# A change to a kernel

A Trainium2 kernel in raw Bass. Each change is traced through the code before it is run; then its result is given, and at the end why.

## The inputs

From the reference program:

~~~python
D_MODEL = 1024
BATCH = 1
SEQ = 1024
DEPTH = 1
PLE_DIM = 256
MIX_WIDTH = D_MODEL
POOL_WIDTH = MIX_WIDTH // 2
POOL_WINDOWS = (2, 4, 8, 16)
N_POOL_GROUPS = len(POOL_WINDOWS)
POOL_GROUP = POOL_WIDTH // N_POOL_GROUPS
HEAD_DIM = 64
ATTN_WIDTH = MIX_WIDTH - POOL_WIDTH
N_Q_HEADS = ATTN_WIDTH // HEAD_DIM
N_KV_HEADS = 2
GQA_GROUP = N_Q_HEADS // N_KV_HEADS
KV_WIDTH = N_KV_HEADS * HEAD_DIM
IN_WIDTH = POOL_WIDTH + ATTN_WIDTH + 2 * KV_WIDTH
WINDOW = 128
BLOCK = 128
D_FF = 4 * D_MODEL
LN_EPS = 1e-5
DEEPNORM_ALPHA = (2 * DEPTH) ** 0.25
DEEPNORM_BETA = (8 * DEPTH) ** -0.25
NEG_INF = -1e30
CHUNK = 64
N_PREV_CHUNKS = 8
BAND = (N_PREV_CHUNKS + 1) * CHUNK
H_A = 8
H_B = 8
W_A = H_A * HEAD_DIM
W_B = H_B * HEAD_DIM
W_MIX = W_A + W_B
W_IN = 3 * W_MIX
REL_CLIP = 128
SB_BLOCK = 128
D_FF_2 = 2816
CONV_WIDTH = 3
N_MOD = 6
EPS = 1e-6
_drawn_inputs = setup_inputs
def setup_inputs(seed=0):
    out = dict(first_inputs(seed))
    for name, value in second_inputs(seed + 1).items():
        if name != "x":
            out[name + "_2"] = value
    return out
def setup_inputs(seed=0):
    import zlib
    import numpy as np
    out = dict(_drawn_inputs(seed))
    spreads = {}
    factors = {'attn_sinks': 8.0, 'ln1_b': 2.676, 'b_ple_gate': 8.0, 'conv_b_2': 5.569}
    for name, (base, spread) in spreads.items():
        noise = np.random.default_rng([zlib.crc32(name.encode()), seed]).standard_normal(out[name].shape)
        drawn = base * np.exp(spread * noise) if base else spread * noise
        out[name] = __import__('jax').numpy.asarray(drawn.astype(out[name].dtype))
    for name, factor in factors.items():
        out[name] = (out[name] * factor).astype(out[name].dtype)
    return out
~~~

## The kernel

This version passes the check below. Parts that the changes do not touch are left out, as marked.

~~~python
import concourse.bass as bass
from concourse import mybir
from contextlib import ExitStack
F32 = mybir.dt.float32
F32R = mybir.dt.float32r
I32 = mybir.dt.int32
ALU = mybir.AluOpType
ACT = mybir.ActivationFunctionType
ds = bass.ds
P = 128
D = 1024
S = 1024
KT = D // P
RT = S // P
HB = 512
# ... lines 16 to 24 left out
SEGMENTS = [
    ("in", 1, ["S"] * 6 + ["D"] * 4),
    ("out", 1, ["M"] * 4 + ["MM"] * 4),
    ("ffa", 1, ["S"] * 3),
    ("ff", 7, ["M"] * 4 + ["S"] * 4),
    ("ffb", 1, ["M"] * 4 + ["S"]),
# ... lines 31 to 37 stand in the diff
    ("upb", 1, ["M"] * 4 + ["S"] * 5),
]
def stream_table():
    table, unit, tile, chunk, loads = {}, 0, 0, 0, [0, 0]
    for name, n, units in SEGMENTS:
        rows, at = [], list(loads)
# ... lines 44 to 50 stand in the diff
        per = [at[0] - loads[0], at[1] - loads[1]]
        table[name] = dict(n=n, rows=rows, unit=unit, tile=tile, chunk=chunk, per=per,
                           tiles=t, units=len(units))
        unit += n * len(units)
        tile += n * t
        chunk += n * ((sum(u[0] == "M" for u in units) + 3) // 4)
        loads = [loads[0] + n * per[0], loads[1] + n * per[1]]
    return table
SEG = stream_table()
class Chain:
    def __init__(self, eng, sem):
        self.eng, self.sem, self.base, self.n, self.at = eng, sem, 0, 0, None
    def enter(self, i, per, first=0):
        self.base += self.n - first * per
        self.at, self.per, self.n = i, per, 0
    def leave(self, times):
        assert self.n == self.per, (self.n, self.per)
        self.base, self.at, self.n = self.base + times * self.per, None, 0
    def link(self, ins):
        ins.then_inc(self.sem, 1)
        self.n += 1
        if self.at is None:
            self.eng.wait_ge(self.sem, self.base + self.n)
        else:
            self.eng.wait_ge(self.sem, self.at * self.per + (self.base + self.n))
def build(nc, x, p, w_in, w_pool, pool_scale, attn_sinks, w_out, ln1_g, ln1_b, w_ff1, w_ff2,
# ... lines 77 to 80 left out
    w_ada, w_in2, w_out2, w_up, w_down = w_ada_2[0], w_in_2[0], w_out_2[0], w_up_2[0], w_down_2[0]
    out = out[0]
    ctx = ExitStack()
    with ctx:
        ctx.enter_context(nc.allow_non_contiguous_dma("per-feature vectors go to partitions"))
        def sem(name):
            return ctx.enter_context(nc.semaphore(name))
# ... lines 88 to 92 left out
        def place(name, shape, dt, at):
            return nc.alloc_sbuf_tensor_at(name, shape, dt, offset=at)
        KB = 1024
        R_T = region(64 * KB)
        R_A = region(32 * KB)
        R_H = region(32 * KB)
        R_M = region(32 * KB)
        R_S = region(20 * KB)
        R_W = region(10 * KB)
        R_B = region(26 * KB + 64)
# ... lines 103 to 107 left out
        actT_hi = place("actT_hi", [P, KT, S], F32R, R_T)
        actT_lo = place("actT_lo", [P, KT, S], F32R, R_T + 32 * KB)
        acc = place("acc", [P, RT, D], F32, R_A)
# ... lines 111 to 115 left out
        rows3 = place("rows3", [P, RT, D], F32, R_M)
# ... lines 117 to 136 left out
        raw = place("raw", [P, 2, 10 * P], F32, R_W)
        evac = place("evac", [P, 2, S], F32, R_B)
        turned_f = place("turned_f", [P, 4, HB], F32, R_B)
        row_a = place("row_a", [P, D], F32, R_B + 8 * KB)
        row_b = place("row_b", [P, D], F32, R_B + 12 * KB)
        gate_s = place("gate_s", [P, 2, S], F32, R_B)
        ple_s = place("ple_s", [P, S], F32, R_B + 8 * KB)
        gprod = place("gprod", [P, S], F32, R_B + 12 * KB)
        h_last = place("h_last", [P, S], F32, R_B + 16 * KB)
        sq_cols = place("sq_cols", [P, S], F32, R_B + 20 * KB)
        xT = place("xT", [P, KT, S], F32, R_M)
# ... lines 148 to 150 left out
        mod_T = place("mod_T", [P, 4, HB], F32, R_H + 16 * KB)
        sq_sum = place("sq_sum", [P, S], F32, R_H + 24 * KB)
        rdiag = place("rdiag", [P, RT, P], F32, R_H + 28 * KB)
# ... lines 154 to 160 stand in the diff
        row_g = place("row_g", [P, D], F32, R_B + 16 * KB)
        bias1 = place("bias1", [P, 2, 2 * P], F32, R_B + 24 * KB)
        sums = place("sums", [P, 2, S], F32, R_B + 8 * KB)
        d_hi = place("d_hi", [P, S], F32R, R_B + 16 * KB)
        d_lo = place("d_lo", [P, S], F32R, R_B + 20 * KB)
        pT1_hi = place("pT1_hi", [P, RT * 2 * P], F32R, R_B + 8 * KB)
        pT1_lo = place("pT1_lo", [P, RT * 2 * P], F32R, R_B + 16 * KB)
# ... lines 168 to 170 left out
        prob2 = place("prob2", [P, 2, NA], F32, R_B)
        pT2_hi = place("pT2_hi", [P, 2, NA], F32R, R_B + 5 * KB)
        pT2_lo = place("pT2_lo", [P, 2, NA], F32R, R_B + 10 * KB)
        bias2 = [place(f"bias2{b}", [P, 2, NA], F32, R_B + (15 + 5 * b) * KB) for b in range(2)]
        stick = place("stick", [P, 3, HB], F32, R_B)
        tail = place("tail", [P, 2, S + 4], F32, R_B + 6 * KB)
        keep = place("keep", [P, 2, HB], F32, R_B + 14368)
        wt = place("wt", [P, 2, 2, HB], F32R, R_B + 18464)
        mix_gate = place("mix_gate", [P, D], F32, R_A + 28 * KB)
        oa_junk = place("oa_junk", [P, HB], F32, R_A + 28 * KB)
        sq_b = [place(f"sq_b{n}", [P, 2 * P], F32, R_S + (5 * n + 4) * KB) for n in range(4)]
        sq_pair = place("sq_pair", [P, 2 * P], F32, R_W + 4 * KB)
        w0_hi = place("w0_hi", [P, 4, D], F32R, R_T + 16 * KB)
# ... lines 184 to 190 stand in the diff
        ident = small("ident", [P, P])
        passed = small("passed", [P, HB])
        quarter = (place("quarter_a", [P, 2, P], F32, R_W + 9 * KB), small("quarter_b", [P, 2, P]))
# ... lines 194 to 200 left out
        gab = small("gab", [P, 8])
        cw = small("cw", [P, 3, 44])
        cb = small("cb", [P, 44])
        rsq_a = small("rsq_a", [P, 8])
        rsq_b = small("rsq_b", [P, 8])
# ... lines 206 to 216 left out
        rms = small("rms", [P, 16])
# ... lines 218 to 221 left out
        eps = small("eps", [P, 2])
# ... lines 223 to 225 left out
        pd = ctx.enter_context(nc.psum_tensor("pd", [P, 2, 2 * HB], F32))
        pt = ctx.enter_context(nc.psum_tensor("pt", [P, 4, HB], F32))
        x_mid = nc.dram_tensor("x_mid", [S, D], F32).ap()
# ... lines 229 to 232 left out
        raw_in = [sem("raw_in0"), sem("raw_in1")]
        split_hi = sem("split_hi")
        w_ready = sem("w_ready")
# ... lines 236 to 239 left out
        m_free = sem("m_free")
        tp_done = sem("tp_done")
        tp_hi = sem("tp_hi")
# ... lines 243 to 246 left out
        o_rows = sem("o_rows")
        jb_done = sem("jb_done")
        jb_hi = sem("jb_hi")
        jb_lo = sem("jb_lo")
# ... lines 251 to 256 stand in the diff
        consts = sem("consts")
        gsetup = sem("gsetup")
        vecs = sem("vecs")
# ... lines 260 to 322 left out
        mix_gate_in = sem("mix_gate_in")
# ... lines 324 to 338 left out
        b_pv = sem("b_pv")
        c0_done = sem("c0_done")
        c0_free = sem("c0_free")
# ... lines 342 to 348 stand in the diff
        m2_row = sem("m2_row")
        fin_rdy = sem("fin_rdy")
        stored = [sem("stored0"), sem("stored1")]
        def row_base(name):
            return {"h1": 0, "h2": 8}[name]
        TILE = {n: SEG[n]["tile"] for n in SEG}
        CH = {n: SEG[n]["chunk"] for n in SEG}
        UN = {n: SEG[n]["unit"] for n in SEG}
        T_FF, T_UP = TILE["ffa"], TILE["upa"]
        NC2 = SEG["up"]["n"]
# ... lines 359 to 422 left out
        PLAN_A = pair_plan()
# ... lines 424 to 445 left out
        def unit_of(name, i, c):
            seg = SEG[name]
            u, slot, load, t = seg["rows"][c]
            def val(per, base):
                return base if i is None else i * per + base
            if u == "M":
                j = sum(r_[0] == "M" for r_ in seg["rows"][:c])
                hi, lo = mv_hi[:, j % 4, :], mv_lo[:, j % 4, :]
                free = (m_rows, val(8, 8 * CH[name])) if j == 0 else None
                if name == "out2":
                    hi, lo = (w0_hi[:, j, :], w0_lo[:, j, :]) if j < 4 else (w1_hi[:, j - 4, :], w1_lo[:, j - 4, :])
                    free = (c0_done, 16) if j >= 4 else None
            else:
                T = TILE[name] + t
                nk = 10 if name == "gate" else 8
                hi = st_hi[:, T % 2, 0:nk, :].rearrange("p k n -> p (k n)")
                lo = st_lo[:, T % 2, 0:nk, :].rearrange("p k n -> p (k n)")
                free = (tile_done, val(seg["tiles"], T - 1))
                if (name, c) == ("in2a", 1):
                    hi, lo = (w_[:, :, :].rearrange("p k n -> p (k n)") for w_ in (wq_hi, wq_lo))
# ... lines 466 to 471 stand in the diff
            landed = SEG["in2a"]["rows"][u % 6][2] + u // 6 * 48
            return hi, lo, raw[:, slot, 0:D], (raw_in[slot], landed), UN["in2a"] + u + 1
        def next_unit(q, e):
# ... lines 475 to 480 left out
        def _(sp):
# ... lines 482 to 489 left out
            def room(name, i, c):
                g = UN[name] + c
                if i is None:
                    if g >= 2:
                        sp.wait_ge(w_ready, g - 1)
                else:
                    sp.wait_ge(w_ready, i * SEG[name]["units"] + (g - 1))
            for c, (u, slot, _, _) in enumerate(SEG["in"]["rows"]):
                room("in", None, c)
                if c < 2:
                    for r in range(4 * c, 4 * c + 4):
                        sp.dma_start(acc[:, r, :], x[r * P:(r + 1) * P, :]).then_inc(x_in[c], 16)
                if c < 6:
                    col = c * P if c < 4 else 1024 + (c - 4) * P
                    sp.dma_start(raw_k(slot, 0, 8), w_in_t[:, :, col:col + P]).then_inc(raw_in[slot], 16)
                else:
                    for hh in range(2):
                        col = 512 + 64 * (c - 6) + 256 * hh
                        sp.dma_start(raw_k(slot, 0, 8)[:, :, 64 * hh:64 * hh + 64],
                                     w_in_t[:, :, col:col + 64]).then_inc(raw_in[slot], 16)
# ... lines 510 to 519 left out
            def out_unit(c):
                room("out", None, c)
                slot = SEG["out"]["rows"][c][1]
                if c < 4:
                    sp.dma_start(raw[:, slot, 0:D], w_out[c * P:(c + 1) * P, :]).then_inc(raw_in[slot], 16)
                else:
                    for hh in range(2):
                        at = HB + 64 * (c - 4) + 256 * hh
                        sp.dma_start(raw[64 * hh:64 * hh + 64, slot, 0:D], w_out[at:at + 64, :])\
                            .then_inc(raw_in[slot], 16)
            for c in range(6):
                out_unit(c)
            for r in range(RT):
# ... lines 533 to 536 left out
                sp.dma_start(acc[:, r, :], x[r * P:(r + 1) * P, :]).then_inc(x_back[r], 16)
            for c in range(6, 8):
                out_unit(c)
            def ff_units(name, i, i0):
                m, t = 0, 0 if name == "ffa" else 3
                for c, (u, slot, _, _) in enumerate(SEG[name]["rows"]):
                    room(name, None if isinstance(i, int) else i, c)
                    sp.sem_inc(loads, 1)
                    if u == "S":
                        sp.dma_start(raw_k(slot, 0, 8), ff1_t[:, :, ds((i * 4 + (4 * i0 + t)) * P, P)])\
                            .then_inc(raw_in[slot], 16)
                        t += 1
                    else:
                        sp.dma_start(raw[:, slot, 0:D], w_ff2[ds((i * 4 + (4 * i0 + m)) * P, P), :])\
                            .then_inc(raw_in[slot], 16)
# ... lines 552 to 562 left out
            with sp.Fori(0, SEG["gate"]["n"]) as i:
                for c, (u, slot, _, _) in enumerate(SEG["gate"]["rows"]):
                    room("gate", i, c)
                    sp.dma_start(raw_k(slot, 0, 8), gate_t[:, :, ds((i * 2 + c) * P, P)]).then_inc(raw_in[slot], 16)
                    sp.dma_start(raw_k(slot, 8, 10), ple_t[:, :, ds((i * 2 + c) * P, P)]).then_inc(raw_in[slot], 16)
            def in2_load(name, base, i, c):
                _, slot, _, _ = SEG[name]["rows"][c]
                room(name, i, c)
                at = (base + (c if name == "in2b" and (i, c // 3) != (0, 0) else c + 2) % 3 * 512) // P + c // 3
                sp.dma_start(raw_k(slot, 0, 8), in2_t[:, :, ds((i * 2 + at) * P, P)]).then_inc(raw_in[slot], 16)
            for i in range(SEG["in2a"]["n"]):
                for c in range(SEG["in2a"]["units"]):
                    if (i, c) == (0, 3):
# ... lines 576 to 580 left out
                        for r in range(RT):
                            sp.dma_start(x_mid[r * P:(r + 1) * P, :], acc[:, r, :]).then_inc(mid_out, 16)
                    in2_load("in2a", 0, i, c)
            for i in range(SEG["in2b"]["n"]):
                for c in range(SEG["in2b"]["units"]):
                    in2_load("in2b", 1536, i, c)
            for c, (u, slot, _, _) in enumerate(SEG["out2"]["rows"]):
                if c == 0:
                    sp.wait_ge(gate_out, 32)
                    sp.wait_ge(oa_sq, 8)
# ... lines 591 to 599 stand in the diff
                sp.sem_inc(loads, 1)
                at = 0 if i is None else i
                if m is None:
                    col = (at * 4 + (base + t // 2 + (t % 2) * (DFF2 // P))) * P
                    sp.dma_start(raw_k(slot, 0, 8), up_t[:, :, ds(col, P)]).then_inc(raw_in[slot], 16)
                else:
                    sp.dma_start(raw[:, slot, 0:D], w_down[ds((at * 4 + (base + m)) * P, P), :])\
                        .then_inc(raw_in[slot], 16)
# ... lines 608 to 629 left out
        def _(pool):
            def split(name, i, c):
# ... lines 632 to 637 left out
                pool.wait_ge(raw_in[slot], val(seg["per"][slot], load))
                if u == "M":
# ... lines 640 to 643 left out
                    if name == "out" and m >= 4:
                        if m == 4:
                            pool.wait_ge(pv_done, 64)
                        hi, lo = mw_hi[:, j, :], mw_lo[:, j, :]
                    else:
                        if j == 0 and ch > 0:
                            pool.wait_ge(m_rows, val(8, 8 * ch))
                        hi, lo = mv_hi[:, j, :], mv_lo[:, j, :]
                else:
                    T = TILE[name] + t
# ... lines 654 to 664 left out
                    hi = st_hi[:, at_slot, 0:size // P, :].rearrange("p k n -> p (k n)")
                    lo = st_lo[:, at_slot, 0:size // P, :].rearrange("p k n -> p (k n)")
                src = raw[:, slot, 0:size]
                nk = size // P
                pool.tensor_tensor(hi.rearrange("p (k n) -> p k n", n=P), src.rearrange("p (k n) -> p k n", n=P),
                                   ones[:, :].unsqueeze(1).to_broadcast([P, nk, P]), ALU.mult).then_inc(split_hi, 1)
                pool.wait_ge(split_hi, val(seg["units"], g + 1))
                pool.tensor_tensor(lo, src, hi.bitcast(F32), ALU.subtract).then_inc(w_ready, 1)
# ... lines 673 to 690 left out
            pool.sem_inc(base_consts, 1)
            split("in", None, 0)
            split("in", None, 1)
            pool.wait_ge(w_ready, 2)
# ... lines 695 to 703 left out
            for name in ("in", "out"):
                for c in range(2 if name == "in" else 0, SEG[name]["units"]):
# ... lines 706 to 708 left out
            pool.wait_ge(w_ready, UN["in2a"] + 2)
# ... lines 710 to 713 left out
                                   fill=0.0, base=0, pattern=[[-1, P]], channel_multiplier=1).then_inc(b_cut, 1)
            squares = [0]
            def add_quarter(d, s):
                out_, b = quarter_features(d), slice(64 * (d % 2), 64 * (d % 2) + 64)
# ... lines 718 to 723 stand in the diff
            def add_squares(n, part):
                f = out_features(1, n // 4, n % 4 // 2)[:, n % 2 * 2 * P:(n % 2 + 1) * 2 * P]
                if n < 4:
                    if part == 0:
                        squares[0] += 1
                        pool.wait_ge(o_rows, 2 * n + 2)
                        pool.tensor_tensor(sq_b[n][:, :], f, f, ALU.mult).then_inc(ob_sq, 1)
                    return
                squares[0] += 1
                if part == 0:
                    pool.wait_ge(o_rows, 2 * n + 2)
                    pool.wait_ge(ob_sq, max(2 * n - 4, 4))
                    pool.tensor_tensor(sq_pair[:, :], f, f, ALU.mult).then_inc(ob_sq, 1)
                else:
                    pool.wait_ge(ob_sq, 2 * n - 3)
                    pool.tensor_tensor(sq_b[n % 4][:, :], sq_b[n % 4][:, :], sq_pair[:, :], ALU.add).then_inc(ob_sq, 1)
            for i in range(SEG["in2a"]["n"]):
                for c in range(2 if i == 0 else 0, SEG["in2a"]["units"]):
# ... lines 742 to 750 stand in the diff
                for part in range(2):
                    d = quarter_ended(s - 7 - part)
                    if d is not None and d % 2:
                        add_squares(d // 2, part)
        @block.tensor
        def _(pe):
# ... lines 757 to 761 left out
            def transposes(name, src, kts, halves=(0, 1)):
                for half in halves:
                    for n, kt in enumerate(kts):
# ... lines 765 to 771 left out
            def turn_job(name, half, n):
                job, src = TPJ[name] + 8 * half + n, rows3 if name == "m2" else acc
                kt = block_of(name, n)
# ... lines 775 to 800 left out
            def first_tiles(name, unit, ch):
                pe.wait_ge(w_ready, unit + 2)
                pe.wait_ge(m_free, 8 * ch + 7)
                half_tile(name, 1, 0)
                pe.wait_ge(m_free, 8 * ch + 8)
# ... lines 806 to 893 left out
            def jobs2(i, q, part):
                for e, kind, half, k in part:
# ... lines 896 to 911 left out
                    bank = half if q >= 5 else 0
# ... lines 913 to 920 left out
            def jobs3(s):
                for q, e, kind, half, k in stick_jobs(s):
                    hi, lo, bank = 4 * NJ1 + NJ2 * q, 4 * NJ1 + NL2 * q, BANK3[e]
# ... lines 924 to 928 left out
                    else:
                        if k == 0:
                            if half == 0:
                                pe.wait_ge(w_ready, UN["in2a"] + 3 * q + "QKV".index(kind) + 1)
                            done = {"Q": half - 1 if q > 5 else 0, "K": 1 + half, "V": 3 + half}[kind]
# ... lines 934 to 1182 left out
            def scores2(z0):
                pair, _, qt, n = step2(z0)
# ... lines 1185 to 1224 left out
            def outputs2(z):
# ... lines 1226 to 1236 left out
                for j in range(n):
                    kt = qt - n + 1 + j
# ... lines 1239 to 1258 left out
            def scores3(z0):
                pair, _, qt, c, nt, kt0 = stick_step(z0)
# ... lines 1261 to 1303 left out
            def first_half_row(n):
                r, h = n // 2, n % 2
                if n == 0:
                    pe.wait_ge(w_ready, UN["out2"] + 4)
                    pe.wait_ge(tp_lo, TPJ["o2"] + 8)
                if n >= 2:
                    pe.wait_ge(c0_free, n - 1)
# ... lines 1311 to 1315 left out
            def beside3(s):
# ... lines 1317 to 1325 left out
                elif s == 97:
                    pe.wait_ge(c0_free, 16)
# ... lines 1328 to 1338 left out
            def second_row(r):
                row(r, 0, CH["out2"] + 1, actT_hi, actT_lo, 4, 4, (w1_hi, w1_lo))
            pe.sem_inc(m_rows, 8)
            pe.sem_inc(tile_done, 24)
            pe.wait_ge(m_free, 8 * CH["out2"] + 8)
# ... lines 1344 to 1349 stand in the diff
            pe.sem_inc(tp_done, 8)
            second_row(2)
            second_row(3)
# ... lines 1353 to 1356 left out
            def up_chunk(i, name, nh, first, last=False):
                at = 0 if i is None else i
                per = 0 if i is None else 8
                for j in range(2 if name == "ups" else 1, 2 * nh + (not last)):
                    chunk_tile(name, at, j, per, nh, first, 8 * CH[name] - 2 + j if j < 3 else None)
                ready = first + 2 * nh
                if not last:
                    pe.wait_ge(x_used, at * per + ready)
                    pe.wait_ge(w_ready, at * SEG[name]["units"] + (UN[name] + nh))
# ... lines 1366 to 1369 left out
                else:
                    def waits(r):
                        pe.wait_ge(t_free, ready - r)
                        pe.wait_ge(m_free, 8 * CH[name] + r - 1)
                        if r:
                            pe.wait_ge(x_used, ready - 2)
                            pe.wait_ge(w_ready, UN[name] + nh)
                    early_rows(0, CH[name], name, nh, waits, lambda: pe.wait_ge(x_used, ready))
# ... lines 1378 to 1385 left out
        def _(act):
# ... lines 1387 to 1394 left out
            def tp_plain(name, n, hi_of):
                for b in n:
                    job = TPJ[name] + b
                    act.wait_ge(tp_done, job + 1)
                    act.activation(hi_of(b), pt[:, job % 4, :], ACT.Copy).then_inc(tp_hi, 1)
            def tp_scaled(name, scale_of, bias_of):
                for b in range(16):
# ... lines 1402 to 1405 left out
                    kt = b % 8
                    bias = bias_of(kt) if bias_of else 0.0
                    act.activation(evac[:, 0, (b % 2) * HB:(b % 2 + 1) * HB], pt[:, job % 4, :], ACT.Identity,
                                   bias=bias, scale=scale_of(kt)).then_inc(tp_hi, 1)
            def to_actT(nk, k0=0):
                def f(b):
                    half, kt = b // nk, b % nk
# ... lines 1413 to 1422 left out
            for t in range(5):
                tile_out(0, 0, t, evac_att)
                if t:
                    act.wait_ge(pool_mm, t)
                    act.activation(ypool[:, t - 1, :], pt[:, 0:2, :].rearrange("p a b -> p (a b)"), ACT.Copy,
                                   scale=pscale[:, t - 1:t]).then_inc(pool_out, 1)
# ... lines 1429 to 1439 left out
            def stick_weight_hi(u):
                if u is not None:
                    hi, _, src, landed, _ = stick_unit(u)
# ... lines 1443 to 1446 left out
            def job_hi(i, n, kv, ends, q, q_slot=0, one=False):
                for e, kind, half in ends:
                    act.wait_ge(jb_done, i * (2 * NJ2) + (n + e + 1))
                    bank = 0 if one else BANK3[e] if q is not None and q != "alone" and q >= 5 else half
# ... lines 1451 to 1471 left out
            def exps1(g):
# ... lines 1473 to 1476 left out
                act.activation(prob1[:, g % RING, 3:n + 4], logit1[:, g % 3, 3:n + 4], ACT.Exp,
                               bias=nmx[:, s:s + 1], scale=-1.0, accum_out=den[:, s:s + 1]).then_inc(p_ready, 1)
            def scale1(g):
                n, s = step1(g)[3] * P, g % 16
                act.wait_ge(rinv1_rdy, scalings(g, True))
                act.activation(prob1[:, g % RING, 4:4 + n], prob1[:, g % RING, 4:4 + n], ACT.Copy,
                               scale=rinv[:, s:s + 1]).then_inc(scaled_by_act, 1)
# ... lines 1484 to 1521 left out
            def turned_rows(name, bs, cols):
                for b in bs:
                    job, kt = TPJ[name] + b, b % 8
# ... lines 1525 to 1530 left out
                    if b % 2:
                        act.activation(actT_hi[:, kt, b // 8 * HB:(b // 8 + 1) * HB], pt[:, job % 4, :], ACT.Identity,
                                       bias=bk, scale=gk).then_inc(tp_odd, 1)
# ... lines 1534 to 1542 left out
            def weight_hi(name, i, c):
                hi, _, src, free, landed, _ = unit_of(name, i, c)
# ... lines 1545 to 1592 left out
            def gate_weight(c):
                act.wait_ge(ple_done, c - 1)
                weight_hi("gate", c // 2, c % 2)
# ... lines 1596 to 1637 left out
            def last_root(half):
                act.wait_ge(sq_rows, half + 1)
                act.activation(rms[:, 4 * half:4 * half + 4], pd[:, 0, half * HB:half * HB + 4], ACT.Sqrt,
                               bias=eps[:, 1:2], scale=1.0 / D).then_inc(rms_rows, 1)
# ... lines 1642 to 1671 left out
            def exps2(z):
                s, n = col2(z), step2(z)[3] * P
                act.wait_ge(nm_ready, N1 + z + 1)
                act.activation(prob2[:, z % 2, 0:n], prob2[:, z % 2, 0:n], ACT.Exp, bias=nmx[:, s:s + 1],
                               scale=-1.0, accum_out=den[:, s:s + 1]).then_inc(p_ready, 1)
            def parts2(z):
# ... lines 1678 to 1681 left out
                act.activation(pT2_hi[:, z % 2, 0:n], ptT[:, 0:n], ACT.Copy).then_inc(pt_hi_s, 1)
            for z in range(N2 + 2):
                if 2 <= z < N2 + 2:
                    parts2(z - 2)
                if 1 <= z <= N2:
                    q, part = 1 + (z - 1) // 16, ended(PLAN_A[(z - 1) % 16])
# ... lines 1688 to 1692 left out
            def signs(z):
# ... lines 1694 to 1698 left out
                act.activation(keep[:, z % 2, 0:n], x, ACT.Sigmoid, scale=-1.0).then_inc(b_keep, 1)
# ... lines 1700 to 1702 left out
            def turned_hi(z):
# ... lines 1704 to 1707 left out
                act.activation(wt[:, z % 2, 0, 0:n], pt[:, 2 + z % 2, 0:n], ACT.Copy).then_inc(b_wh, 1)
            def quarter_low(d, z):
# ... lines 1710 to 1712 left out
                act.activation(quarter[d % 2][:, :, :], quarter_bank(d % 2)[:, :, 1, :], ACT.Copy).then_inc(q_low, 1)
            def quarter_move(d):
                b = slice(64 - 64 * (d % 2), P - 64 * (d % 2))
                act.wait_ge(q_added, d + 1)
                act.activation(quarter_features(d), quarter[d % 2][b, :, :], ACT.Copy).then_inc(q_moved, 1)
            def mixed_hi(b, bank=None):
                job, half, kt = TPJ["o2"] + b, b // 4 % 2, b // 8 * 4 + b % 4
                if bank is None:
                    bank = out_features(b // 8, b % 4, half)
                    if b == 8:
                        act.wait_ge(c0_done, 16)
# ... lines 1724 to 1736 stand in the diff
                        act.wait_ge(oa_sq, s - 2)
                    act.activation(oa_junk[:, :], rows2[:, s - 2, 0:HB], ACT.Square,
                                   accum_out=ssq[:, s - 2:s - 1]).then_inc(oa_sq, 1)
                if 72 <= s < 76:
                    mix_weight_hi(s - 72)
                if 75 <= s < 79:
                    for b in range(2 * (s - 75), 2 * (s - 74)):
# ... lines 1744 to 1751 stand in the diff
                if 3 <= s < NS + 3:
                    turned_hi(s - 3)
                if s < NS:
# ... lines 1755 to 1762 left out
                if d is not None:
                    quarter_low(d, s - 4)
                d = quarter_ended(s - 5)
# ... lines 1766 to 1773 stand in the diff
                    .then_inc(m2_rms, 1)
            def m2_scale(r):
                act.wait_ge(m2_rinv, r + 1)
                act.activation(rows3[:, r, :], acc[:, r, :], ACT.Copy, scale=rsq_m[:, r:r + 1]).then_inc(m2_row, 1)
            def m2_turned(bs):
                for b in bs:
                    job, kt = TPJ["m2"] + b, block_of("m2", b)
                    act.wait_ge(tp_done, job + 1)
                    act.wait_ge(tp_lo, job - 3)
                    kw = dict(bias=modT[:, 24 + kt:25 + kt], scale=modT[:, 32 + kt:33 + kt])
                    act.activation(turned_f[:, b % 4, :], pt[:, job % 4, :], ACT.Identity, **kw).then_inc(tp_hi, 1)
# ... lines 1785 to 1794 stand in the diff
                    m2_turned(range(4 * (r - 5), 4 * (r - 4)))
            m2_turned(range(8, 16))
            def up_out(i, name, nh, first, cv0, last=False):
# ... lines 1798 to 1827 left out
        def _(dve):
            ch = Chain(dve, vchain)
            link = ch.link
            def split(hi, lo, src, sem_):
                link(dve.tensor_copy(hi, src))
                dve.tensor_tensor(lo, src, hi.bitcast(F32), ALU.subtract).then_inc(sem_, 1)
# ... lines 1834 to 1836 left out
            def tp_lo_plain(name, n, hi_of, lo_of):
                for b in n:
                    job = TPJ[name] + b
                    dve.wait_ge(tp_hi, job + 1)
# ... lines 1841 to 1848 left out
            dve.tensor_tensor(c_act[:, :], c_act[:, :], c_col[:, :], ALU.mult).then_inc(ada_used, 2)
# ... lines 1850 to 1888 left out
            def stick_weight_lo(u):
                if u is not None:
                    hi, lo, src, _, n = stick_unit(u)
                    dve.wait_ge(split_hi, n)
                    dve.tensor_tensor(lo, src, hi.bitcast(F32), ALU.subtract).then_inc(w_ready, 1)
            def job_lo(i, n, kv, ends, q, q_slot=0, one=False):
                for e, kind, half in ends:
# ... lines 1896 to 1898 left out
                    bank = 0 if one else BANK3[e] if q is not None and q != "alone" and q >= 5 else half
                    src = pd[:, q_slot if kind == "Q" else 0, bank * HB:(bank + 1) * HB]
                    cols = slice(half * HB, (half + 1) * HB)
                    if kind == "Q":
                        hi, lo = kv["q"]
                        dve.scalar_tensor_tensor(out=lo[:, cols], in0=src, scalar=QSCALE, in1=hi[:, cols].bitcast(F32),
                                                 op0=ALU.mult, op1=ALU.subtract).then_inc(jb_lo, 1)
                    elif kind == "K":
                        hi, lo = kv["k"]
# ... lines 1908 to 1969 left out
            def pdr(r):
                return pd[:, (r + 1) % 2, :]
# ... lines 1972 to 2163 left out
            def top2(z):
                pair, hh, _, n = step2(z)
# ... lines 2166 to 2179 left out
            def head_out(g):
# ... lines 2181 to 2189 left out
                dve.sem_inc(o_half, 1)
# ... lines 2191 to 2197 left out
            for z in range(N2 + 4):
# ... lines 2199 to 2202 left out
                if 1 <= z <= N2:
                    q, part = 1 + (z - 1) // 16, ended(PLAN_A[(z - 1) % 16])
# ... lines 2205 to 2210 left out
            def tails(z):
# ... lines 2212 to 2223 left out
                dve.tensor_tensor(w, w, tail[:, f % 2, c1 - n + 1:c1 + 1], ALU.mult).then_inc(b_w, 1)
            def turned_lo3(z):
                n = stick_step(z)[4] * P
                dve.wait_ge(b_wh, z + 1)
                dve.tensor_tensor(wt[:, z % 2, 1, 0:n], pt[:, 2 + z % 2, 0:n], wt[:, z % 2, 0, 0:n].bitcast(F32),
                                  ALU.subtract).then_inc(b_ws, 1)
            def quarter_add(d):
                dve.wait_ge(q_low, d + 1)
                dve.tensor_tensor(quarter[d % 2][:, :, :], quarter_bank(d % 2)[:, :, 0, :], quarter[d % 2][:, :, :],
                                  ALU.add).then_inc(q_added, 1)
            def inverse_roots(out_, sums_, width):
                n = out_.shape[1]
                v, t = rsq_v[:, 0:n], rsq_t[:, 0:n]
                link(dve.tensor_scalar(v, sums_, 1.0 / width, RMS_EPS, ALU.mult, ALU.add))
                link(dve.tensor_scalar(out_.bitcast(I32), v.bitcast(I32), -0.5, 1597463007.0, ALU.mult, ALU.add))
                for _ in range(3):
                    link(dve.tensor_tensor(t, out_, out_, ALU.mult))
                    link(dve.tensor_tensor(t, t, v, ALU.mult))
                    link(dve.tensor_scalar(t, t, -0.5, 1.5, ALU.mult, ALU.add))
                    link(dve.tensor_tensor(out_, out_, t, ALU.mult))
            def mixed_lo(b, bank=None):
                job, half, kt = TPJ["o2"] + b, b // 4 % 2, b // 8 * 4 + b % 4
                if bank is None:
# ... lines 2247 to 2269 stand in the diff
                    inverse_roots(rsq_a[:, :], ssq[:, 0:8], HB)
                if 72 <= s < 76:
                    mix_weight_lo(s - 72)
                if 75 <= s < 79:
# ... lines 2274 to 2289 stand in the diff
                if 1 <= s <= NS:
                    tails(s - 1)
                if 3 <= s < NS + 3:
# ... lines 2293 to 2300 left out
                beside3(s)
                if 1 <= s <= 3 * NB + 2:
                    for q, e, kind, half in stick_ends(s - 2):
# ... lines 2304 to 2310 stand in the diff
                link(dve.tensor_tensor(gt[:, :], pdr(r), row_gate[:, :], ALU.mult))
                dve.tensor_tensor(acc[:, r, :], acc[:, r, :], gt[:, :], ALU.add).then_inc(m_free, 1)
            def second_sum(r):
# ... lines 2314 to 2325 stand in the diff
            def m2_low(bs):
                for b in bs:
                    job, kt = TPJ["m2"] + b, block_of("m2", b)
                    c = slice(b // 8 * HB, (b // 8 + 1) * HB)
                    if b % 2:
                        odd[0] += 1
                        dve.wait_ge(tp_odd, odd[0])
                        dve.tensor_tensor(actT_lo[:, kt, c], turned_f[:, b % 4, :], actT_hi[:, kt, c].bitcast(F32),
                                          ALU.subtract).then_inc(tp_lo, 1)
# ... lines 2335 to 2348 stand in the diff
                    m2_low(range(4 * (r - 6), 4 * (r - 5)))
            m2_root(RT - 1)
            m2_low(range(8, 16))
            dve.wait_ge(row_b_in, 16)
            weight_lo("upa", None, 2)
            def up_tiles(i, name, nh, first, f0, last=False):
                at = 0 if i is None else i
                per = 0 if i is None else 8
                for j in range(nh):
                    dve.wait_ge(x_used, at * per + (first + 2 * j))
                    for v in range(2):
# ... lines 2360 to 2369 left out
                        if v == 0:
                            ins.then_inc(cv_done, 1)
                            dve.wait_ge(cv_done, at * 4 + (f0 + j + 1))
                            dve.sem_inc(x_used, 1)
# ... lines 2374 to 2382 left out
                    dve.wait_ge(m_rows, at * 8 + 8 * CH[name])
# ... lines 2384 to 2386 left out
            def down_rows(i, name):
                at = 0 if i is None else i
                for r in range(RT):
                    gated_row(r, row_b, gated2, at * 8 + (8 * CH[name] + r),
                              lambda: dve.wait_ge(m_rows, at * 8 + (8 * CH[name] + r + 1)))
# ... lines 2392 to 2436 left out
~~~

## The check

Each version is built for the chip and then run in the instruction-level simulator with its race detector on. The run must end, and the outputs must be finite and agree with the reference within bounds. A version can fail by a data race, a semaphore race, a deadlock, NaN or inf, wrong values, a read of memory that it has not written, or a refusal by the build. The simulator fills memory that was never written with NaN and refuses most reads of bytes that still belong to an earlier tile.

## Change 1, to the kernel above

~~~diff
--- before.py
+++ after.py
@@ -31,7 +31,7 @@
     ("gate", 4, ["D"] * 2),
     ("in2a", 2, ["S"] * 6),
     ("in2b", 2, ["S"] * 6),
-    ("out2", 1, ["M"] * 8),
+    ("out2", 1, ["M", "M", "ML", "ML"] * 2),
     ("upa", 1, ["S"] * 3),
     ("ups", 1, ["M"] * 2 + ["S"] * 4),
     ("up", 4, ["M"] * 4 + ["S"] * 8),
@@ -44,7 +44,7 @@
         t = 0
         for c, u in enumerate(units):
             slot = (unit + c) % 2
-            at[slot] += 32 if u in ("D", "MM") else 16
+            at[slot] += 32 if u in ("D", "MM") else 0 if u == "ML" else 16
             u = u[0]
             rows.append((u, slot, at[slot], t))
             t += u != "M"
@@ -154,7 +154,6 @@
         AW = 6 * D // 8
         ada_raw = place("ada_raw", [P, 2, AW], F32, R_B + 16 * KB)
         ada_acc = place("ada_acc", [P, AW], F32, R_B + 22 * KB)
-        gated1 = place("gated1", [P, D], F32, R_B + 16 * KB)
         gated2 = place("gated2", [P, D], F32, R_B + 8 * KB)
         cv = place("cv", [P, 2, S], F32, R_B + 16 * KB)
         sq_junk = place("sq_junk", [P, D], F32, R_B + 20 * KB)
@@ -184,7 +183,8 @@
         w0_lo = place("w0_lo", [P, 4, D], F32R, R_T + 48 * KB)
         w1_hi = place("w1_hi", [P, 4, D], F32R, R_T)
         w1_lo = place("w1_lo", [P, 4, D], F32R, R_T + 32 * KB)
-        half_gated = place("half_gated", [P, 2, HB], F32, R_S)
+        late_raw = [place(f"late_raw{n}", [P, D], F32, at)
+                    for n, at in enumerate((R_M + 24 * KB, R_M + 28 * KB, R_S + 5 * KB, R_S + 10 * KB))]
         pw = place("pw", [P, 4, P], F32, R_H)
         pwr_hi = place("pwr_hi", [P, 4, P], F32R, R_H + 2 * KB)
         pwr_lo = place("pwr_lo", [P, 4, P], F32R, R_H + 4 * KB)
@@ -251,6 +251,7 @@
         loads = sem("loads")
         mid_out = sem("mid_out")
         mid_in = sem("mid_in")
+        mid_last = sem("mid_last")
         x_in = [sem("x_in0"), sem("x_in1")]
         x_back = [sem(f"x_back{r}") for r in range(RT)]
         base_consts = sem("base_consts")
@@ -342,7 +343,9 @@
         oa_sq = sem("oa_sq")
         ob_sq = sem("ob_sq")
         ob_sums = sem("ob_sums")
-        m2_sum = sem("m2_sum")
+        ob_roots = sem("ob_roots")
+        late_in = [sem(f"late_in{n}") for n in range(4)]
+        w_gated = sem("w_gated")
         m2_sq = sem("m2_sq")
         m2_rms = sem("m2_rms")
         m2_rinv = sem("m2_rinv")
@@ -466,6 +469,8 @@
                     free = None
             return (hi, lo, raw[:, slot, 0:10 * P if name == "gate" else D], free, (raw_in[slot], val(seg["per"][slot], load)),
                     val(seg["units"], UN[name] + c + 1))
+        def mix_raw(c):
+            return late_raw[c // 4 * 2 + c % 2][:, :] if c % 4 >= 2 else raw[:, SEG["out2"]["rows"][c][1], 0:D]
         def stick_unit(u):
             slot, at = (UN["in2a"] + u) % 2, (TILE["in2a"] + u + 1) % 2
             hi, lo = (w_[:, at, 0:8, :].rearrange("p k n -> p (k n)") for w_ in (st_hi, st_lo))
@@ -591,9 +596,15 @@
                     sp.dma_start(mix_gate[:, :], bass.AP(gate_rows, 0, [[0, P], [1, D]])).then_inc(mix_gate_in, 16)
                 if c == 4:
                     sp.wait_ge(b_pv, 3 * NB)
-                    sp.dma_start(rows3[:, :, :], x_mid.rearrange("(r p) n -> p r n", p=P)).then_inc(mid_in, 16)
-                room("out2", None, c)
-                sp.dma_start(raw[:, slot, 0:D], w_out2[c * P:(c + 1) * P, :]).then_inc(raw_in[slot], 16)
+                    sp.dma_start(rows3[:, 0:6, :], x_mid[0:6 * P, :].rearrange("(r p) n -> p r n", p=P))\
+                        .then_inc(mid_in, 16)
+                    sp.wait_ge(w_ready, UN["out2"] + 4)
+                    sp.dma_start(rows3[:, 6:8, :], x_mid[6 * P:S, :].rearrange("(r p) n -> p r n", p=P))\
+                        .then_inc(mid_last, 16)
+                if c % 4 < 2:
+                    room("out2", None, c)
+                sp.dma_start(mix_raw(c), w_out2[c * P:(c + 1) * P, :])\
+                    .then_inc(late_in[c // 4 * 2 + c % 2] if c % 4 >= 2 else raw_in[slot], 16)
             def up_load(name, i, c, base, t, m):
                 _, slot, _, _ = SEG[name]["rows"][c]
                 room(name, i, c)
@@ -718,6 +729,10 @@
                 pool.wait_ge(b_cut, diagonals(min(s, NS - 1)))
                 if squares[0]:
                     pool.wait_ge(ob_sq, squares[0])
+                if gated[0]:
+                    pool.wait_ge(w_gated, gated[0])
+                if s >= 94:
+                    pool.wait_ge(w_ready, UN["out2"] + min(s - 89, 8))
                 pool.wait_ge(q_moved, d + 1)
                 pool.tensor_tensor(out_, out_, quarter[d % 2][b, :, :], ALU.add).then_inc(o_rows, 1)
                 pool.wait_ge(o_rows, d + 1)
@@ -742,9 +757,31 @@
                     split("in2a", i, c)
             for c in range(5):
                 split("in2b", 0, c)
+            def gate_weight(c, part):
+                a = slice(part * HB, (part + 1) * HB)
+                if part == 0:
+                    if c == 0:
+                        pool.wait_ge(mix_gate_in, 16)
+                    if c % 4 >= 2:
+                        pool.wait_ge(late_in[c // 4 * 2 + c % 2], 16)
+                    else:
+                        pool.wait_ge(*unit_of("out2", None, c)[4])
+                pool.tensor_tensor(mix_raw(c)[:, a], mix_raw(c)[:, a], mix_gate[:, a], ALU.mult).then_inc(w_gated, 1)
+                gated[0] += 1
+            def late_low(c):
+                hi, lo, _, _, _, n = unit_of("out2", None, c)
+                pool.wait_ge(split_hi, n)
+                pool.tensor_tensor(lo, mix_raw(c), hi.bitcast(F32), ALU.subtract).then_inc(w_ready, 1)
+            gated = [0]
+            gate_at = {58: 0, 60: 1, 62: 2, 64: 3, 84: 4, 86: 5, 88: 6, 90: 7}
             for s in range(NS + 9):
                 if s < NS and stick_step(s)[3] == 0:
                     cut(s)
+                for part in range(2):
+                    if s - part in gate_at:
+                        gate_weight(gate_at[s - part], part)
+                if 94 <= s < 98:
+                    late_low(s - 90)
                 d = quarter_ended(s - 6)
                 if d is not None:
                     add_quarter(d, s)
@@ -1344,6 +1381,7 @@
             pe.wait_ge(w_ready, UN["out2"] + 8)
             pe.wait_ge(tp_lo, TPJ["o2"] + 12)
             second_row(0)
+            pe.wait_ge(ob_roots, 1)
             second_row(1)
             pe.wait_ge(o_rows, 32)
             square_sums(sq_b[2:4], (ob_sq, 28), pt[:, 0, 0:4], ob_sums)
@@ -1724,13 +1762,14 @@
                     act.wait_ge(o_rows, 8 * (b % 4) + 4 * half + 4)
                 else:
                     act.wait_ge(tp_done, job + 1)
-                act.activation(actT_hi[:, kt, half * HB:(half + 1) * HB], bank, ACT.Copy).then_inc(tp_hi, 1)
+                act.activation(actT_hi[:, kt, half * HB:(half + 1) * HB], bank, ACT.Copy,
+                               scale=gab[:, kt:kt + 1]).then_inc(tp_hi, 1)
             def mix_weight_hi(c):
-                hi, _, src, free, landed, _ = unit_of("out2", None, c)
-                act.wait_ge(*landed)
+                hi, _, _, free, _, _ = unit_of("out2", None, c)
+                act.wait_ge(w_gated, 2 * c + 2)
                 if free:
                     act.wait_ge(*free)
-                act.activation(hi, src, ACT.Copy, scale=gab[:, c:c + 1]).then_inc(split_hi, 1)
+                act.activation(hi, mix_raw(c), ACT.Copy).then_inc(split_hi, 1)
             def beside3(s):
                 if 2 <= s < 10:
                     if s > 2:
@@ -1744,8 +1783,8 @@
                         mixed_hi(b, pd[:, 0, b % 2 * HB:(b % 2 + 1) * HB])
                 if 94 <= s < 98:
                     mix_weight_hi(s - 90)
-                if 95 <= s < 99:
-                    for b in range(2 * s - 182, min(2 * s - 180, 15)):
+                if 95 <= s < 97:
+                    for b in range(2 * s - 182, 2 * s - 180):
                         mixed_hi(b)
             act.wait_ge(o_done, 8)
             for s in range(NS + 6):
@@ -1766,8 +1805,13 @@
                 if d is not None:
                     quarter_move(d)
             act.sem_inc(t_free, 24)
+            def side_root(half):
+                act.wait_ge(ob_sums, half + 1)
+                sums_ = pt[:, 0, 0:4] if half else pd[:, 0, 0:4]
+                act.activation(rms[:, 8 + 4 * half:12 + 4 * half], sums_, ACT.Sqrt, bias=eps[:, 1:2], scale=1.0 / HB)\
+                    .then_inc(ob_roots, 1)
             def m2_square(r):
-                act.wait_ge(m2_sum, r + 1)
+                act.wait_ge(m_free, 8 * (CH["out2"] + 1) + r + 1)
                 act.activation(rows3[:, r, :], acc[:, r, :], ACT.Square, accum_out=ssq[:, r:r + 1]).then_inc(m2_sq, 1)
                 act.wait_ge(m2_sq, r + 1)
                 act.activation(rms[:, r:r + 1], ssq[:, r:r + 1], ACT.Sqrt, bias=eps[:, 1:2], scale=1.0 / D)\
@@ -1785,10 +1829,14 @@
                     if b % 2:
                         act.activation(actT_hi[:, kt, b // 8 * HB:(b // 8 + 1) * HB], pt[:, job % 4, :], ACT.Identity,
                                        **kw).then_inc(tp_odd, 1)
-            mixed_hi(15)
+            side_root(0)
+            for b in range(12, 16):
+                mixed_hi(b)
             weight_hi("upa", None, 0)
             weight_hi("upa", None, 1)
             for r in range(RT):
+                if r == 3:
+                    side_root(1)
                 m2_square(r)
                 m2_scale(r)
                 if r in (5, 6):
@@ -2247,23 +2295,23 @@
                     bank = out_features(b // 8, b % 4, half)
                 c = slice(half * HB, (half + 1) * HB)
                 dve.wait_ge(tp_hi, job + 1)
-                dve.tensor_tensor(actT_lo[:, kt, c], bank, actT_hi[:, kt, c].bitcast(F32), ALU.subtract)\
+                dve.scalar_tensor_tensor(out=actT_lo[:, kt, c], in0=bank, scalar=gab[:, kt:kt + 1],
+                                         in1=actT_hi[:, kt, c].bitcast(F32), op0=ALU.mult, op1=ALU.subtract)\
                     .then_inc(tp_lo, 1)
             def mix_weight_lo(c):
-                hi, lo, src, _, _, n = unit_of("out2", None, c)
+                hi, lo, _, _, _, n = unit_of("out2", None, c)
                 dve.wait_ge(split_hi, n)
-                dve.scalar_tensor_tensor(out=lo, in0=src, scalar=gab[:, c:c + 1], in1=hi.bitcast(F32),
-                                         op0=ALU.mult, op1=ALU.subtract).then_inc(w_ready, 1)
+                dve.tensor_tensor(lo, mix_raw(c), hi.bitcast(F32), ALU.subtract).then_inc(w_ready, 1)
             def first_half_sum(n):
                 r, h = n // 2, n % 2
                 c = slice(h * HB, (h + 1) * HB)
                 dve.wait_ge(c0_done, n + 1)
                 if n == 0:
                     dve.wait_ge(mid_in, 16)
-                dve.scalar_tensor_tensor(out=half_gated[:, h, :], in0=pd[:, 0, c], scalar=rsq_a[:, r:r + 1],
-                                         in1=mix_gate[:, c], op0=ALU.mult, op1=ALU.mult).then_inc(c0_free, 1)
-                dve.wait_ge(c0_free, n + 1)
-                link(dve.tensor_tensor(rows3[:, r, c], rows3[:, r, c], half_gated[:, h, :], ALU.add))
+                if n == 12:
+                    dve.wait_ge(mid_last, 16)
+                dve.scalar_tensor_tensor(out=rows3[:, r, c], in0=pd[:, 0, c], scalar=rsq_a[:, r:r + 1],
+                                         in1=rows3[:, r, c], op0=ALU.mult, op1=ALU.add).then_inc(c0_free, 1)
             def beside3(s):
                 if s == 16:
                     dve.wait_ge(oa_sq, 8)
@@ -2274,16 +2322,12 @@
                     for b in range(2 * (s - 75), 2 * (s - 74)):
                         mixed_lo(b, pd[:, 0, b % 2 * HB:(b % 2 + 1) * HB])
                 if 79 <= s < 95:
-                    if s == 79:
-                        dve.wait_ge(mix_gate_in, 16)
                     first_half_sum(s - 79)
-                if s == 99:
-                    dve.wait_ge(ob_sums, 1)
-                    inverse_roots(rsq_b[:, 0:4], pd[:, 0, 0:4], HB)
-                if 94 <= s < 98:
-                    mix_weight_lo(s - 90)
-                if 95 <= s < 99:
-                    for b in range(2 * s - 182, min(2 * s - 180, 15)):
+                    if s == 94:
+                        dve.wait_ge(c0_free, 16)
+                        dve.sem_inc(m_free, 8)
+                if 95 <= s < 97:
+                    for b in range(2 * s - 182, 2 * s - 180):
                         mixed_lo(b)
             link(dve.memset(tail[:, :, S:S + 1], 1.0))
             for s in range(NS + 7):
@@ -2304,7 +2348,6 @@
                         if kind != "T" and half:
                             stick_weight_lo(next_unit(q, e))
             dve.sem_inc(x_used, 24)
-            dve.sem_inc(m_free, 8)
             def gated_row(r, row_gate, gt, mf, sem_wait):
                 sem_wait()
                 dve.wait_ge(m_free, mf)
@@ -2314,12 +2357,11 @@
                 done = 8 * (CH["out2"] + 1) + r
                 dve.wait_ge(m_rows, done + 1)
                 dve.wait_ge(m_free, done)
-                if r:
-                    dve.wait_ge(m2_sum, r)
-                dve.scalar_tensor_tensor(out=gated1[:, :], in0=pdr(r), scalar=rsq_b[:, r:r + 1], in1=mix_gate[:, :],
-                                         op0=ALU.mult, op1=ALU.mult).then_inc(m_free, 1)
-                dve.wait_ge(m_free, done + 1)
-                dve.tensor_tensor(acc[:, r, :], rows3[:, r, :], gated1[:, :], ALU.add).then_inc(m2_sum, 1)
+                dve.scalar_tensor_tensor(out=acc[:, r, :], in0=pdr(r), scalar=rsq_b[:, r:r + 1], in1=rows3[:, r, :],
+                                         op0=ALU.mult, op1=ALU.add).then_inc(m_free, 1)
+            def side_rows(half):
+                dve.wait_ge(ob_roots, half + 1)
+                link(dve.reciprocal(rsq_b[:, 4 * half:4 * half + 4], rms[:, 8 + 4 * half:12 + 4 * half]))
             def m2_root(r):
                 dve.wait_ge(m2_rms, r + 1)
                 dve.reciprocal(rsq_m[:, r:r + 1], rms[:, r:r + 1]).then_inc(m2_rinv, 1)
@@ -2335,14 +2377,15 @@
                     else:
                         dve.wait_ge(tp_hi, job + 1)
                         split(actT_hi[:, kt, c], actT_lo[:, kt, c], turned_f[:, b % 4, :], tp_lo)
+            side_rows(0)
+            for b in range(12, 16):
+                mixed_lo(b)
             second_sum(0)
-            mixed_lo(15)
             weight_lo("upa", None, 0)
             weight_lo("upa", None, 1)
             for r in range(1, RT):
                 if r == 4:
-                    dve.wait_ge(ob_sums, 2)
-                    inverse_roots(rsq_b[:, 4:8], pt[:, 0, 0:4], HB)
+                    side_rows(1)
                 second_sum(r)
                 m2_root(r - 1)
                 if r in (6, 7):
~~~

### Trace

1. The hunks in diff order.
   - SEGMENTS and stream_table: `out2` becomes M, M, ML, ML twice, and ML adds 0 to the `raw_in` load count.
   - Buffers: `gated1` and `half_gated` go. `late_raw` takes R_M+24K, R_M+28K, R_S+5K and R_S+10K.
   - Semaphores: `mid_last`, `ob_roots`, `late_in` and `w_gated` come, and `m2_sum` goes.
   - `mix_raw` picks a late buffer or a raw slot.
   - SP: `rows3` is loaded in two DMAs, and late units skip `room`.
   - Pool: it multiplies weights by `mix_gate`, does low parts 4..7, and `add_quarter` gains two waits.
   - PE: it waits for `ob_roots` 1 between second rows 0 and 1.
   - ACT: `gab` scales features instead of weights, blocks 12..14 move after the loop, and `side_root` is new.
   - DVE: the sums are fused with `rows3`, `m_free` += 8 moves to s=94, and `side_rows` replaces `inverse_roots` for `rsq_b`.

2. Counting. `u = u[0]` turns "ML" into "M", so tiles, chunks and the eight units keep their numbers. Each slot gets 16 for c=0/1 and 16 for c=4/5, so per slot is 32. SP increments `raw_in` only for c%4<2, twice per slot. The later `upa` loads start from that same base. Consistent.

3. Arithmetic. Before: features × (gab·w), then × rsq × mix_gate. Now: (gab·features) × (w·mix_gate), then × rsq. `gab[:, kt]` with kt = b//8*4+b%4 is the weight row block c that gab scaled before. `mixed_lo` computes bank·gab − hi, matching the scaled hi. Same value up to rounding.

4. Raw slot reuse. For c=4, SP has waited for `w_ready` UN+4, and c=0 is read by then. c=5 has room UN+4. upa 0 waits for UN+7, beyond unit 4; upa 1 waits for UN+8, beyond unit 5. These reads end in `w_ready` increments, so the slots close.

5. Who orders the in-place gating? Pool waits for `mix_gate_in` 16 and the landed semaphore (`unit_of(...)[4]` is the `raw_in` pair) and writes two halves. ACT waits for `w_gated` 2c+2: c=0 gives 2, c=3 gives 8, c=7 gives 16. The low part waits for split_hi n, which follows ACT's hi. DVE does c 0..3, Pool 4..7. Pool's first late increment follows split_hi for unit 4, whose load needed `w_ready` UN+4, so the two incrementing engines are ordered.

6. Does late_raw 0/1 collide with rows3? It occupies rows3 rows 6 and 7, 4 KiB each. The first DMA covers rows 0..5; `mid_last` waits for UN+4, after both reads of units 2 and 3. DVE waits for `mid_last` at n==12, r=6. Its load does precede the `b_pv` wait, and what else lies in R_M+24K..32K at that time stands in left-out lines. The printed part shows no conflict.

7. late_raw 2/3 are R_S 5..9K and 10..14K. The `sq_b` buffers sit at 4, 9, 14 and 19K, 1 KiB each, so they only touch at the edges. If R_S holds the weight tiles, `upa` writes there later: DVE's `weight_lo("upa", None, 0)` comes after `second_sum(0)`, which waits for a row PE issued after `w_ready` UN+8. ACT's upa 1 needs a load that waited for UN+8. Both follow the last late read. The loads themselves follow `b_pv` 3*NB and `w_ready` UN+4.

8. Can Pool stall at s=58..64 and block others? c=1 needs `w_ready` UN, the last stick weight. Stick weights use two tile slots, and the next unit is split when a job ends, so the last one appears to be split when the last pair's Q job ends. The exact step is in left-out lines; the printed ones show no cycle. At s=94 `late_low(4)` needs ACT's hi, which needs `c0_done` 16, which needs `c0_free` 14 from DVE and `mid_last`. None needs Pool's step 94.

9. `add_quarter` waits `w_ready` UN+min(s-89,8): s=94 gives 5, s=97 gives 8, exactly what Pool's late_low has just caused. `w_gated` is waited at the number issued so far. Neither waits on a future event.

10. `m_free` now rises at s=94. Can PE overwrite PSUM too early? PE then waits for `w_ready` UN+8 and `tp_lo` +12, which is `mixed_lo(11)` at DVE s=96. Row 0 goes to `pdr(0)` = pd[:,1]; row 1 goes to pd[:,0], where the first square sums sit. The added `pe.wait_ge(ob_roots, 1)` holds row 1 until ACT has read them. Where the quarter banks lie is not printed; s=96 covers `tails(95)`.

11. The second sums lie in pt[:,0,0:4]. ACT reads them at r==3, before `m2_scale(3)`. Transposing half 0 takes rows 0..3, so PE's m2 jobs into pt follow ACT's read; the Trainium skill states ACT's queue is strict FIFO.

12. Is there a cycle in the tail? ACT: `side_root(0)`, then blocks 12..15 (up to `o_rows` 32). DVE: `side_rows(0)`, `mixed_lo` 12..15, `second_sum(0)`. PE needs `m_free` 8*CH+8, `w_ready` UN+8, `tp_lo` +12 and `ob_roots` 1 for rows 0 and 1, then `o_rows` 32 and `ob_sq` 28 for the square sums, so `ob_sums` 2 arrives. At DVE r=3, `m2_root(2)` needs ACT r=2, which precedes `side_root(1)`. No loop.

13. Fused sums. `rows3` is operand and output at the same addresses, element by element, with pd as the only PSUM input, which is legal for VectorE. The `rows3` half written by n is read again only in `second_sum`. DVE waited for `c0_free` 16 and then raised `m_free`, so that read is ordered. `second_sum(r)` increments `m_free`, and ACT waits for 8(CH+1)+r+1 before squaring into rows3[:, r]. acc row 7 overlies `mix_gate`, whose last reader is Pool at s=91, before the late weights and row 7. `rms` columns 8..15 are apart from 0..7, and `ob_roots` orders the reciprocals.

14. Weighing. The riskiest access is the late load into rows3 rows 6 and 7 ahead of `b_pv`. Its later side is closed by `sp.wait_ge(w_ready, UN["out2"] + 4)` and `mid_last`; its earlier side rests on unseen placement, as does Pool's stall at s=60. No printed line yields a fault. The forecast is that the version passes.

Verdict before the run: it passes the check (chance of passing: 75 in 100).

### Result

The version passed the check. It also gave the right result on a Trainium2 chip.

## Why change 1 passed

A near version failed with a semaphore race:

~~~text
SemaphoreRace: SP (I-484) increments semaphore 100:raw_in0 from 1056 to 1072 and is not ordered after Pool (I-1115)'s wait for it >= 1056, which can be met by SP (I-481) (incremented it to 1056) and also by this update: on hardware the wait may pass after either.
~~~

From that version to this one:

~~~diff
--- before.py
+++ after.py
@@ -32,5 +32,5 @@
     ("in2a", 2, ["S"] * 6),
     ("in2b", 2, ["S"] * 6),
-    ("out2", 1, ["M"] * 8),
+    ("out2", 1, ["M", "M", "ML", "ML"] * 2),
     ("upa", 1, ["S"] * 3),
     ("ups", 1, ["M"] * 2 + ["S"] * 4),
@@ -45,5 +45,5 @@
         for c, u in enumerate(units):
             slot = (unit + c) % 2
-            at[slot] += 32 if u in ("D", "MM") else 16
+            at[slot] += 32 if u in ("D", "MM") else 0 if u == "ML" else 16
             u = u[0]
             rows.append((u, slot, at[slot], t))
@@ -345,4 +345,5 @@
         ob_sums = sem("ob_sums")
         ob_roots = sem("ob_roots")
+        late_in = [sem(f"late_in{n}") for n in range(4)]
         w_gated = sem("w_gated")
         m2_sq = sem("m2_sq")
@@ -603,5 +604,6 @@
                 if c % 4 < 2:
                     room("out2", None, c)
-                sp.dma_start(mix_raw(c), w_out2[c * P:(c + 1) * P, :]).then_inc(raw_in[slot], 16)
+                sp.dma_start(mix_raw(c), w_out2[c * P:(c + 1) * P, :])\
+                    .then_inc(late_in[c // 4 * 2 + c % 2] if c % 4 >= 2 else raw_in[slot], 16)
             def up_load(name, i, c, base, t, m):
                 _, slot, _, _ = SEG[name]["rows"][c]
@@ -761,5 +763,8 @@
                     if c == 0:
                         pool.wait_ge(mix_gate_in, 16)
-                    pool.wait_ge(*unit_of("out2", None, c)[4])
+                    if c % 4 >= 2:
+                        pool.wait_ge(late_in[c // 4 * 2 + c % 2], 16)
+                    else:
+                        pool.wait_ge(*unit_of("out2", None, c)[4])
                 pool.tensor_tensor(mix_raw(c)[:, a], mix_raw(c)[:, a], mix_gate[:, a], ALU.mult).then_inc(w_gated, 1)
                 gated[0] += 1
~~~

The weakest place is a late load that runs ahead. Units 2, 3, 6 and 7 have their own buffers and skip `room`, since `if c % 4 < 2:` guards it. SP can issue unit 2 while Pool has not yet passed its wait for unit 0.

The near version incremented `raw_in[slot]` for every unit. Summing SEGMENTS puts slot 0 at 1040 before `out2`. Unit 0 raises it to 1056, and unit 2, on the same slot, to 1072. Those are the message's numbers, so I-481 is unit 0's load, I-484 unit 2's, and Pool I-1115 the wait in `gate_weight(0, 0)`.

The rule comes from the message: an increment may not be able to meet a wait when it is ordered neither after that wait nor after the increments that the wait counted. The Trainium skill's DMA page gives the hardware reason: two DMAs in flight that share a semaphore can fill each other's count before the first has landed.

Here `late_in[c // 4 * 2 + c % 2]` gives each late load a semaphore raised once, and "ML" adds 0, so the `raw_in` targets are 1056 for unit 0 and 1072 for unit 4 (1088 in the near version). Unit 4's load follows `sp.wait_ge(w_ready, UN["out2"] + 4)`, and `upa` unit 0 waits for `UN["out2"] + 7`, so each later increment on slot 0 follows the earlier wait. The near version was not run on a chip.

The trace in hindsight. The forecast was right. Steps 2 and 4 carry the decisive facts: "SP increments `raw_in` only for c%4<2" and the `room` values UN+4, UN+7 and UN+8, all correct on recount. They were used for counts and slot reuse; no step asked whether an early late load could meet unit 0's wait, which is what `late_in` prevents. Step 5 named only the `raw_in` pair and left `late_in` untested. Steps 6, 8, 10 and 11 rested partly on left-out lines: the earlier use of R_M, the last stick weight's split, the quarter banks and the `m2` transposes. The result settles the doubts about the early load into rows 6 and 7 and about Pool stalling at s=60.

To carry over. When a DMA load gets its own buffer and stops waiting for room in the shared slots, and nothing else orders it after the earlier wait or the increments that wait counted, check that its completion no longer counts on the shared slot's semaphore, and that the table of expected counts drops it too.
